# Start of the FFN's Strassen section: a side buffer for one up-weight half, earlier reload of the up buffer, and a new order of preparation and B22 work in the first steps

A Trainium2 kernel in Tile, reviewed for correctness before it was run.

## The reference

~~~python
import jax, jax.numpy as jnp
from jax import lax
import numpy as np
D_MODEL = 1024
BATCH = 1
SEQ = 1024
DEPTH = 1
CHUNK = 128
GM_GROUPS = 8
GM_WIDTH = 512
GM_GROUP_DIM = GM_WIDTH // GM_GROUPS
N_HEADS = 8
N_KV_HEADS = 2
HEAD_DIM = 64
Q_PER_KV = N_HEADS // N_KV_HEADS
Q_WIDTH = N_HEADS * HEAD_DIM
KV_WIDTH = N_KV_HEADS * HEAD_DIM
WINDOW = 128
BLOCK = 128
N_BRANCH = 2
D_FF = ((-(-8 * D_MODEL // 3) + 255) // 256) * 256
IN_WIDTH = 2 * GM_WIDTH + Q_WIDTH + 2 * KV_WIDTH + N_BRANCH * D_MODEL
N_MOD = 6
EPS = 1e-6
NEG_INF = -1e30
kernel_name = "hybrid_gmlp_swa_alibi_adaln_encoder"
def rmsnorm(x, gain):
    xf = x.astype(jnp.float32)
    y = xf * lax.rsqrt(jnp.mean(xf * xf, axis=-1, keepdims=True) + EPS)
    return (y * gain.astype(jnp.float32)).astype(x.dtype)
def alibi_slopes():
    h = jnp.arange(1, N_HEADS + 1, dtype=jnp.float32)
    return jnp.exp2(-8.0 * h / N_HEADS)
def gmlp_branch(u, v, v_gain, w_s, b_s):
    b, s, _ = u.shape
    u = jax.nn.gelu(u)
    v = rmsnorm(jax.nn.gelu(v), v_gain)
    v = v.reshape(b, s // CHUNK, CHUNK, GM_GROUPS, GM_GROUP_DIM)
    mixed = jnp.einsum('gts,bnsgc->bntgc', w_s, v) + b_s.T[None, None, :, :, None]
    return u * mixed.reshape(b, s, GM_WIDTH)
def window_attention_branch(q, k, v, q_gain, k_gain, sink):
    b, s, _ = q.shape
    nb = s // BLOCK
    q = rmsnorm(q.reshape(b, s, N_HEADS, HEAD_DIM), q_gain)
    k = rmsnorm(k.reshape(b, s, N_KV_HEADS, HEAD_DIM), k_gain)
    v = v.reshape(b, s, N_KV_HEADS, HEAD_DIM)
    qb = q.reshape(b, nb, BLOCK, N_KV_HEADS, Q_PER_KV, HEAD_DIM)
    def band(t):
        tp = jnp.pad(t, ((0, 0), (BLOCK, BLOCK), (0, 0), (0, 0)))
        tp = tp.reshape(b, nb + 2, BLOCK, N_KV_HEADS, HEAD_DIM)
        return jnp.concatenate([tp[:, :-2], tp[:, 1:-1], tp[:, 2:]], axis=2)
    kb, vb = band(k), band(v)
    logits = jnp.einsum('bnqkgd,bnskd->bnkgqs', qb, kb).astype(jnp.float32) * (HEAD_DIM ** -0.5)
    qi = jnp.arange(BLOCK)[:, None]
    kj = jnp.arange(3 * BLOCK)[None, :]
    dist = jnp.abs(kj - BLOCK - qi)
    kpos = jnp.arange(nb)[:, None] * BLOCK - BLOCK + jnp.arange(3 * BLOCK)[None, :]
    valid = (dist <= WINDOW)[None] & ((kpos >= 0) & (kpos < s))[:, None, :]
    slopes = alibi_slopes().reshape(N_KV_HEADS, Q_PER_KV)
    bias = -slopes[:, :, None, None] * dist.astype(jnp.float32)[None, None]
    logits = jnp.where(valid[None, :, None, None], logits + bias[None, None], NEG_INF)
    sink_logit = jnp.broadcast_to(
        sink.astype(jnp.float32).reshape(1, 1, N_KV_HEADS, Q_PER_KV, 1, 1),
        logits.shape[:-1] + (1,))
    probs = jax.nn.softmax(jnp.concatenate([logits, sink_logit], axis=-1), axis=-1)[..., :-1]
    out = jnp.einsum('bnkgqs,bnskd->bnqkgd', probs.astype(vb.dtype), vb)
    return out.reshape(b, s, Q_WIDTH)
def hybrid_layer(x, c, w_ada, b_ada, norm1_g, w_in, gm_v_g, gm_w_s, gm_b_s,
                 q_norm_g, k_norm_g, attn_sink, w_a, w_b, w_o, norm2_g,
                 w_ffn_in, w_ffn_out):
    mod = jax.nn.silu(c) @ w_ada + b_ada
    sh1, sc1, gt1, sh2, sc2, gt2 = jnp.split(mod[:, None, :], N_MOD, axis=-1)
    h = rmsnorm(x, norm1_g) * (1.0 + sc1) + sh1
    z = h @ w_in
    cuts = np.cumsum([GM_WIDTH, GM_WIDTH, Q_WIDTH, KV_WIDTH, KV_WIDTH, D_MODEL]).tolist()
    u, v, q, k, va, gate_a, gate_b = jnp.split(z, cuts, axis=-1)
    a_out = gmlp_branch(u, v, gm_v_g, gm_w_s, gm_b_s) @ w_a
    b_out = window_attention_branch(q, k, va, q_norm_g, k_norm_g, attn_sink) @ w_b
    merged = jax.nn.sigmoid(gate_a) * a_out + jax.nn.sigmoid(gate_b) * b_out
    x = x + gt1 * (merged @ w_o)
    h2 = rmsnorm(x, norm2_g) * (1.0 + sc2) + sh2
    f_gate, f_up = jnp.split(h2 @ w_ffn_in, 2, axis=-1)
    x = x + gt2 * ((jax.nn.silu(f_gate) * f_up) @ w_ffn_out)
    return x
def setup_inputs(seed: int = 0) -> dict:
    key = jax.random.key(seed)
    ks = jax.random.split(key, 20)
    f32 = jnp.float32
    def nrm(k, shape, scale):
        return jax.random.normal(k, shape, f32) * scale
    def gain(k, shape):
        return 1.0 + 0.02 * jax.random.normal(k, shape, f32)
    L, D = DEPTH, D_MODEL
    return {
        "x": nrm(ks[0], (BATCH, SEQ, D), 1.0),
        "c": nrm(ks[1], (BATCH, D), 1.0),
        "w_ada": nrm(ks[2], (L, D, N_MOD * D), 0.5 * D ** -0.5),
        "b_ada": nrm(ks[3], (L, N_MOD * D), 0.02),
        "norm1_g": gain(ks[4], (L, D)),
        "w_in": nrm(ks[5], (L, D, IN_WIDTH), D ** -0.5),
        "gm_v_g": gain(ks[6], (L, GM_WIDTH)),
        "gm_w_s": nrm(ks[7], (L, GM_GROUPS, CHUNK, CHUNK), CHUNK ** -0.5),
        "gm_b_s": gain(ks[8], (L, GM_GROUPS, CHUNK)),
        "q_norm_g": gain(ks[9], (L, HEAD_DIM)),
        "k_norm_g": gain(ks[10], (L, HEAD_DIM)),
        "attn_sink": nrm(ks[11], (L, N_HEADS), 0.5),
        "w_a": nrm(ks[12], (L, GM_WIDTH, D), GM_WIDTH ** -0.5),
        "w_b": nrm(ks[13], (L, Q_WIDTH, D), Q_WIDTH ** -0.5),
        "w_o": nrm(ks[14], (L, D, D), D ** -0.5),
        "norm2_g": gain(ks[15], (L, D)),
        "w_ffn_in": nrm(ks[16], (L, D, 2 * D_FF), D ** -0.5),
        "w_ffn_out": nrm(ks[17], (L, D_FF, D), D_FF ** -0.5),
    }
def reference(x, c, w_ada, b_ada, norm1_g, w_in, gm_v_g, gm_w_s, gm_b_s,
              q_norm_g, k_norm_g, attn_sink, w_a, w_b, w_o, norm2_g,
              w_ffn_in, w_ffn_out):
    for l in range(DEPTH):
        x = hybrid_layer(x, c, w_ada[l], b_ada[l], norm1_g[l], w_in[l], gm_v_g[l],
                         gm_w_s[l], gm_b_s[l], q_norm_g[l], k_norm_g[l], attn_sink[l],
                         w_a[l], w_b[l], w_o[l], norm2_g[l], w_ffn_in[l], w_ffn_out[l])
    return x
_drawn_inputs = setup_inputs
def setup_inputs(seed=0):
    import zlib
    import numpy as np
    out = dict(_drawn_inputs(seed))
    spreads = {}
    factors = {'b_ada': 2.792,
     'norm1_g': 8.0,
     'gm_v_g': 8.0,
     'gm_b_s': 8.0,
     'q_norm_g': 8.0,
     'k_norm_g': 8.0,
     'attn_sink': 8.0,
     'norm2_g': 8.0}
    for name, (base, spread) in spreads.items():
        noise = np.random.default_rng([zlib.crc32(name.encode()), seed]).standard_normal(out[name].shape)
        drawn = base * np.exp(spread * noise) if base else spread * noise
        out[name] = __import__('jax').numpy.asarray(drawn.astype(out[name].dtype))
    for name, factor in factors.items():
        out[name] = (out[name] * factor).astype(out[name].dtype)
    return out
~~~

## The kernel before

This version passed the check below.

Parts that the change does not touch are left out, as marked.

~~~python
from contextlib import ExitStack
import concourse.bass as bass
import concourse.tile as tile
from concourse import mybir
from concourse.masks import make_identity
from concourse._compat import with_exitstack
F32 = mybir.dt.float32
F32R = mybir.dt.float32r
BF16 = mybir.dt.bfloat16
AF = mybir.ActivationFunctionType
ALU = mybir.AluOpType
AX = mybir.AxisListType
PSUM = bass.MemoryType.PSUM
P = 128
D = 1024
S = 1024
KT = D // P
HALF = 512
NT = HALF // P
NB = S // P
GW = 512
GROUPS = 8
HD = 64
NH = 8
NKV = 2
QPK = NH // NKV
DFF = 2816
NF = DFF // P
EPS = 1e-6
NEG = -1e30
UNIT = 1024
FA, FB, FC = 2, 1, 4
PLAIN_GATES = 2
# ... lines 34 to 56 left out
):
# ... lines 58 to 70 left out
    V, A, G, T = (Engine(e) for e in (nc.vector, nc.scalar, nc.gpsimd, nc.tensor))
    pool = lambda name, bufs=1, **kw: tc.tile_pool(name=name, bufs=bufs, **kw)
# ... lines 73 to 78 left out
    dram = ctx.enter_context(tc.tile_pool(name="dram", bufs=1, space=bass.MemoryType.DRAM))
# ... lines 80 to 84 left out
    def mm_bank():
        return psum.tile([P, 512], F32, tag="mm", name=nm("mm"))
    def at_bank():
        return psum.tile([P, 512], F32, tag="at", name=nm("at"))
    def tmp(dt=F32):
        return t2.tile([P, 512], dt, tag="t2", name=nm("t2"))
    def stream(tag):
        return t2.tile([P, 512], F32, tag=tag, name=nm(tag), bufs=2)
    def midt(dt, shape):
        return mid.tile([P, 2048], dt, tag="mid", name=nm("mid")).rearrange(
            "p (a b) -> p a b", a=shape
        )
    def hid():
        return hpool.tile([P, 2048], F32R, tag="h", name=nm("h")).rearrange(
            "p (a b) -> p a b", a=4
        )
    def sm(n, name):
        return small.tile([P, n], F32, tag=name, name=nm(name))
# ... lines 103 to 106 left out
    def after(ins, prev):
        if prev is not None:
            tc.add_manual_dep(
# ... lines 110 to 113 left out
    def raw_unit(src):
        r = wpool.tile([P, UNIT], F32, tag="raw", name=nm("raw"))
        load(r, src)
        return r
    def unit(src, eng=None, raw=None):
        r = raw if raw is not None else raw_unit(src)
        h = wpool.tile([P, UNIT], F32R, tag="wh", name=nm("wh"))
        l = wpool.tile([P, UNIT], F32R, tag="wl", name=nm("wl"))
# ... lines 122 to 128 left out
    ident = const.tile([P, P], F32, tag="ident", name="ident")
    make_identity(nc, ident)
    identr = const.tile([P, P], F32R, tag="identr", name="identr")
    V.tensor_copy(identr, ident)
    ones = const.tile([P, P], F32, tag="ones", name="ones")
    V.memset(ones, 1.0)
    zeros = const.tile([P, P], F32R, tag="zeros", name="zeros")
    V.tensor_scalar(zeros, ones, 0.0, None, op0=ALU.mult)
    nhalf = const.tile([P, 16], F32, tag="nhalf", name="nhalf")
    V.memset(nhalf, -0.5)
    epsc = const.tile([P, 1], F32, tag="epsc", name="epsc")
    V.memset(epsc, EPS)
    cc = const.tile([P, 72], F32, tag="cc", name="cc")
    bada, g1c, g2c, bsT = cc[:, :48], cc[:, 48:56], cc[:, 56:64], cc[:, 64:72]
    base = const.tile([P, 48], F32, tag="base", name="base")
    def load_cond():
        crow = wpool.tile([P, UNIT], F32, tag="raw", name="crow")[0:1, :]
# ... lines 146 to 156 left out
    mod = const.tile([P, 48], F32, tag="mod", name="mod")
    acc_mod = const.tile([P, 48], F32, tag="acc_mod", name="acc_mod")
# ... lines 159 to 187 left out
    x1d = dram.tile([D, S], F32, tag="x1d", name="x1d")
    hd = dram.tile([2, D, HALF], F32, tag="hd", name="hd")
    cd = dram.tile([P, D], F32, tag="cd", name="cd")
    pd = dram.tile([2, KT, 2, P, HALF], F32, tag="pd", name="pd")
    md = dram.tile([2, PLAIN_GATES * P, HALF], F32, tag="md", name="md")
    NP = NF // 2
    wS = dram.tile([NP, P, 4 * HALF], F32, tag="wS", name="wS")
    tA = dram.tile([NP, P, 4 * HALF], F32, tag="tA", name="tA")
    tB = dram.tile([NP, P, 4 * HALF], F32, tag="tB", name="tB")
# ... lines 197 to 199 left out
    silu_c = apool.tile([P, D], F32, tag="silu_c", name="silu_c")
    rows = apool.tile([P, GW + 2 * HD + NH], F32, tag="rows", name="rows")
    vgain, gq, gk = rows[:, :GW], rows[:, GW : GW + HD], rows[:, GW + HD : GW + 2 * HD]
    sinkb = rows[:, GW + 2 * HD :]
    gqk = apool.tile([P, HD], F32, tag="gqk", name="gqk")
    nsink = apool.tile([P, NH], F32, tag="nsink", name="nsink")
    bias = apool.tile([P, NH, 384], BF16, tag="bias", name="bias")
# ... lines 207 to 225 left out
    kbuf = apool.tile([P, 2, NKV, 5 * P], F32R, tag="kbuf", name="kbuf")
# ... lines 227 to 246 left out
    def ss_tile():
        return small.tile([P, 640], F32, tag="ss", name=nm("ss"), bufs=1)
    rcol = [const.tile([P, 5], F32, tag=f"rcol{i}", name=f"rcol{i}") for i in range(4)]
# ... lines 250 to 256 left out
    def modulate(src, rb, k, sc, sh, hH, hL, dst):
# ... lines 258 to 261 left out
        V.scalar_tensor_tensor(out=hL, in0=dst, scalar=shift, in1=hH.bitcast(F32),
                               op0=ALU.add, op1=ALU.subtract)
    def split(src, dh, dl, eng=None):
        A.copy(dh, src)
        (eng or V).tensor_tensor(dl, src, dh.bitcast(F32), op=ALU.subtract)
    def kv_norms(banks, n):
        ms = sm(10, "kms")
# ... lines 269 to 282 left out
    def v_tile(ps):
        vt = attp.tile([P, 2, P], F32R, tag="vt", name=nm("vt"), bufs=5)
# ... lines 285 to 295 left out
    def k_transpose(i, kds):
# ... lines 297 to 304 left out
        A.copy(kbuf[:, 0, :, cols], src)
        V.tensor_tensor(kbuf[:, 1, :, cols], src, kbuf[:, 0, :, cols].bitcast(F32), op=ALU.subtract)
    def q_norm(q):
        qq = tmp()
# ... lines 309 to 318 left out
    def q_split(q):
        q3 = q.rearrange("p (h d) -> p h d", d=HD)
        out = []
        for g in range(2):
            qg = q3[:, g * 4 : g * 4 + 4, :]
            qhl = attp.tile([P, 512], F32R, tag="pt", name=nm("qhl"), bufs=6)
# ... lines 325 to 335 left out
    def window(b, koff):
        lo = max(b - 1, 0)
        hi = min(b + 1, NB - 1)
        return lo - koff, hi - lo + 1, (lo - b + 1) * P
    act = [None]
    def scores(b, koff, kv, qs):
# ... lines 342 to 346 left out
        for j in range(QPK):
# ... lines 348 to 351 left out
            lb = attp.tile([P, 384], F32, tag="lb", name=nm("lb"), bufs=8)[:, :n]
            V.tensor_tensor_reduce(
                out=lb, in0=ps[:, :n], in1=bias[:, h, c0 : c0 + n], op0=ALU.add,
                op1=ALU.min, scale=-1.0, scalar=nsink[:, h : h + 1], accum_out=nmx[:, j : j + 1],
            )
            lbs.append(lb)
# ... lines 358 to 371 left out
    def transposed(lbs):
        pts = []
        for c in range(0, lbs[0].shape[-1], P):
# ... lines 375 to 377 left out
            pH = attp.tile([P, 512], F32R, tag="pt", name=nm("pH"), bufs=6)
            pL = attp.tile([P, 512], F32R, tag="pt", name=nm("pL"), bufs=6)
# ... lines 380 to 382 left out
    def values(b, koff, kv, pts, vts, i, oH, oL):
        lo = window(b, koff)[0]
        po = at_bank()
        for sb, pt in enumerate(pts):
            vt = vts[lo + sb]
            for e in range(2):
                T.matmul(po, vt[:, kv, :], pt[e], start=sb + e == 0,
                         stop=sb == len(pts) - 1 and e == 1)
        rows = slice(kv * HD, (kv + 1) * HD)
        rest = slice((1 - kv) * HD, (2 - kv) * HD)
# ... lines 393 to 397 left out
    EARLY = 6
# ... lines 399 to 401 left out
    def open_ffn():
# ... lines 403 to 405 left out
        for part in range(2):
            t = fp.tile([P, 2048], F32R, tag=f"b22{'hl'[part]}", name=nm("first"))
            firsts[part] = t
    def first_unit(i):
        r = raw_unit(w_gate[EARLY - 2 + i])
        h, l = (firsts[p][:, i * UNIT : (i + 1) * UNIT] for p in range(2))
        A.copy(h, r)
        V.tensor_tensor(l, r, h.bitcast(F32), op=ALU.subtract)
        return h, l
    halo_v = {}
# ... lines 416 to 448 left out
    def half(hf):
        base = hf * NT
        koff = 0 if hf == 0 else NT - 1
        if hf == 0:
# ... lines 453 to 469 left out
            keep_going(total, identr, zeros, 18)
            ss = ss_tile()
            sqs = [midt(F32, 1)[:, 0, :] for _ in range(3)]
            for k in range(KT):
# ... lines 474 to 485 left out
            wq, wk = ([wpool.tile([P, UNIT], F32R, tag=x, name=nm(x)) for x in ("wh", "wl")]
# ... lines 487 to 507 left out
        for k in range(KT):
            if hf == 0:
# ... lines 510 to 523 left out
                for w, w0 in lows:
                    V.tensor_tensor(w[1], w0, w[0].bitcast(F32), op=ALU.subtract)
                lows = []
                A.activation(h4, x[:, HALF:], AF.Identity, bias=sh)
                A.activation(x[:, HALF:], x[:, HALF:], AF.Identity, bias=sh)
                if k == 0:
                    A.copy(wk[0], wk0)
                    rb = ss_tile()
                    A.copy(rb[:, :HALF], rp[0])
                    A.copy(rb[:, HALF:], rp[1])
                    kbk.append(at_bank())
                    kps = [kbk[t // 2][:, (t % 2) * 256 : (t % 2 + 1) * 256] for t in range(nkv)]
                G.tensor_tensor(hl4[:, KT + k, :], x[:, HALF:], h4.bitcast(F32), op=ALU.subtract)
                src = w_kv[1] if k == 4 else w_q[(k + 1) // 2] if k % 2 and k < KT - 1 else None
                if src is not None:
                    raw = raw_unit(src)
                    w_next = [wpool.tile([P, UNIT], F32R, tag=x, name=nm(x)) for x in ("wh", "wl")]
# ... lines 541 to 543 left out
                V.scalar_tensor_tensor(out=hL[k // 4][:, k % 4, :], in0=x[:, :HALF], scalar=sh,
                                       in1=hH[k // 4][:, k % 4, :].bitcast(F32),
                                       op0=ALU.add, op1=ALU.subtract)
                if k == 0:
                    ada_dot(r[:, 0, :], SC1 + k + 1)
# ... lines 549 to 575 left out
            q_parts = [(qps[t], sts[t], wq, oq, 512, True, True) for t in range(NT)]
            k_parts = [(kps[t], ksts[t], wk, ok, 256, hf == 1 or t == 4, hf == 1 or t % 2 or t == 4)
                   for t in range(nkv)]
            for group in ((q_parts, k_parts) if hf == 1 and k == 4 else (q_parts + k_parts,)):
                if hf == 0:
                    if k == 4:
# ... lines 582 to 588 left out
                for e, part in passes:
                    for ps, st, w, o, n, first, last in part:
                        for e1 in ((0, 1) if e is None else (e,)):
                            T.matmul(ps, st[e1 // 2], w[e1 % 2][:, o : o + n],
                                     start=k + e1 == 0 and first,
                                     stop=bool(k == KT - 1 and e1 == 2 and last))
            if k % 2 == 1 and k < KT - 1:
                wq = wq_next
        in_order[0] = False
        if hf == 0:
# ... lines 599 to 603 left out
            for q in range(3):
                n = min(3, KT - 3 * q)
                store(hd[0, 3 * q * P : (3 * q + n) * P, :].rearrange("(a p) t -> p a t", p=P),
                      xt3[q][:, 0, : n * 640].rearrange("p (a t) -> p a t", t=640)[:, :, :HALF])
# ... lines 608 to 618 left out
        for b in range(3):
            w = 512 if hf == 0 and b < 2 else 256
            r = attp.tile([P, 512], F32, tag="pt", name=nm("kraw"), bufs=6)
            (V.tensor_copy if b % 2 else A.copy)(r[:, :w], kbk[b][:, :w])
# ... lines 623 to 636 left out
        due = [0]
        def prepare(eng=G):
            if srcs:
                units.append(unit(srcs.pop(0), eng))
        def begin_unit():
            r = raw_unit(srcs.pop(0))
            h, l = (wpool.tile([P, UNIT], F32R, tag=x, name=nm(x)) for x in ("wh", "wl"))
            A.copy(h, r)
            units.append((h, l))
            return lambda: V.tensor_tensor(l, r, h.bitcast(F32), op=ALU.subtract)
        def prepare_due():
            for _ in range(due[0]):
                prepare()
            due[0] = 0
        def gate_part(wg, pg, ks):
# ... lines 652 to 659 left out
        def u_filler(k, ts):
# ... lines 661 to 668 left out
            if k == KT - 1:
                for t in ts:
                    (V.tensor_copy if t % 2 else A.copy)(ut[:, t, :], ups[t])
            if k % 2 and ts[-1] == NT - 1:
                due[0] += 1
        def gate_filler(i, ks):
            if ks[0] == 0:
                gates0.append(mm_bank())
            gate_part(units[4 + i], gates0[i], ks)
            if ks[-1] == KT - 1 and i < 2:
                due[0] += 1
        fillers = [(u_filler, k, (t, t + 1)) for k in range(KT) for t in (0, 2)]
# ... lines 681 to 698 left out
        kdt = mid.tile([P, 2048], F32, tag="mid", name=nm("kd")).rearrange(
# ... lines 700 to 724 left out
        for t in range(NT):
# ... lines 726 to 737 left out
            if t == 0:
                for i in range(2, nkv, 2):
                    turn_k(i, min(2, nkv - i))
            if t < 2:
                prepare(V)
        vgs = [tmp() for _ in range(NT)]
        vr = sm(NT, "vr")
# ... lines 745 to 780 left out
        for t, vg in enumerate(vgs):
# ... lines 782 to 784 left out
            V.scalar_tensor_tensor(
                out=vL[:, :, cs], in0=v3, scalar=vr[:, t : t + 1], in1=vH[:, :, cs].bitcast(F32),
                op0=ALU.mult, op1=ALU.subtract)
        end_unit()
        for t in range(NT):
# ... lines 790 to 792 left out
        fill(99)
        prepare()
        ws = units[8]
        for gp in range(GROUPS // 2):
            pg = at_bank()
            for e in range(2):
                g = 2 * gp + e
                wc = slice(g * P, (g + 1) * P)
                mm3(pg[:, e * 256 : (e + 1) * 256], (ws[0][:, wc], ws[1][:, wc]),
                    (vH[:, g, :], vL[:, g, :]), True, True)
            for e in range(2):
# ... lines 804 to 813 left out
        sgs = [gate_act(pg) for pg in gates0]
        prepare()
        for ct in range(4):
            pt = at_bank()
# ... lines 818 to 825 left out
        for d in range(KT):
            if hf == 1 or d < 2:
                in_order[0] = True
            if d + 2 < KT and hf == 0:
                wabs.append(unit(w_ab[d + 2]))
            elif d + 2 < KT:
# ... lines 832 to 841 left out
            else:
                gate_sums(PLAIN_GATES, 1)
                gate_high(PLAIN_GATES, 1)
            if hf == 1 and d < 2:
                for t, h, q in tokens_raw[2 * d : 2 * d + 2]:
                    load(t, hd[h, q * HALF : (q + 1) * HALF, :].rearrange("(a p) t -> p a t", p=P))
            wab = wabs[d]
            ms = []
            for j, (o, br) in enumerate(((512, (oH, oL)), (0, (gH, gL)))):
                pb = mm_bank()
                for k in range(4):
                    kc = slice(o + k * P, o + (k + 1) * P)
                    mm3(pb, (wab[0][:, kc], wab[1][:, kc]),
                        (br[0][:, k, :], br[1][:, k, :]), k == 0, k == 3)
                if hf == 0 and (d, j) == (4, 1):
                    col_rstd(ssn, NT, rcol[1])
                if hf == 0 and (d, j) == (5, 0):
                    rb = spread(rcol[1], NT)
                if d < PLAIN_GATES:
# ... lines 861 to 878 left out
            if d < 4:
                if d == 0:
                    ssn = ss_tile()[:, :HALF]
                    xs = [midt(F32, 4), midt(F32, 4)]
                    for q in range(2):
# ... lines 884 to 900 left out
    Q = HALF
    def fpt(name):
        return fps[0].tile([P, 2048], F32R, tag=name, name=nm(name)).rearrange("p (a b) -> p a b", a=4)
    def split_low(src, h, l):
        V.tensor_tensor(l, src, h.bitcast(F32), op=ALU.subtract)
    def split2(src, h, l):
        A.copy(h, src)
        split_low(src, h, l)
    def pool_dma(dst, src):
        nc.gpsimd.dma_start(dst, src)
    def dma(dst, src):
        nc.sync.dma_start(dst, src)
    def wtiles(n=UNIT):
        h = wpool.tile([P, UNIT], F32R, tag="wh", name=nm("wh"))
        l = wpool.tile([P, UNIT], F32R, tag="wl", name=nm("wl"))
# ... lines 916 to 918 left out
    def tokens_begin():
# ... lines 920 to 924 left out
        def low(name, src, k):
            h, l = gblk[name]
            V.tensor_tensor(l[:, k, :], src[:, k, :], h[:, k, :].bitcast(F32), op=ALU.subtract)
        def t1_sum(k):
            V.tensor_tensor(x0[:, k, :], m0[:, k, :], x0[:, k, :], op=ALU.subtract)
            A.copy(t1h[:, k, :], x0[:, k, :])
        def t2_sum(k):
# ... lines 932 to 935 left out
        def t34_sum(q, k):
            m = (m0, m1)[q]
            V.scalar_tensor_tensor(out=m[:, k, :], in0=x0[:, k, :], scalar=shift(k + 4 * q),
                                   in1=m[:, k, :], op0=ALU.subtract, op1=ALU.subtract)
        def t34_split(name, m, k):
            if k == 0:
                gblk[name] = (midt(F32R, 4), midt(F32R, 4))
            A.copy(gblk[name][0][:, k, :], m[:, k, :])
        def b22_low(k):
            V.scalar_tensor_tensor(out=b22l[:, k, :], in0=x1[:, k, :], scalar=shift(k + 4),
                                   in1=b22h[:, k, :].bitcast(F32), op0=ALU.add, op1=ALU.subtract)
        for k in range(5):
            if k < 4:
# ... lines 949 to 967 left out
    GD = range(PLAIN_GATES, KT)
# ... lines 969 to 976 left out
    def gate_sums(d, u):
        if d < KT:
            if not gsum:
                gsum.append(fps[0].tile([P, UNIT], F32, tag="ru", name="gsum"))
            w, g, r = gsum[0], ga_raw[d], gb_raw[d]
            if u == 1:
                V.tensor_tensor(w[:, Q:], r[:, :Q], r[:, Q:], op=ALU.add)
                V.scalar_tensor_tensor(out=w[:, :Q], in0=w[:, Q:], scalar=-1.0, in1=g[:, :Q],
                                       op0=ALU.mult, op1=ALU.subtract)
            else:
                V.tensor_tensor(w[:, Q:], g[:, :Q], r[:, :Q], op=ALU.add)
                V.tensor_tensor(w[:, :Q], g[:, Q:], w[:, :Q], op=ALU.subtract)
                load_gb(d + 1)
    def gate_source(d, u):
# ... lines 991 to 1000 left out
    STEPS = ((0, 0, "B11", "a", True), (0, 1, "B21", "b", True), (1, 0, "T2", "a", False),
             (1, 1, "T1", "c", True), (2, 1, "T3", "a", False), (2, 0, "B22", "c", False),
             (3, 0, "T4", "a", False))
    def multiply(w, part, t, o, first):
        for k in range(4):
# ... lines 1006 to 1008 left out
            for j, (p, q) in enumerate(((h, x), (h, y), (l, x))):
                T.matmul(o, p, q, start=first and k + j == 0, stop=k == 3 and j == 2,
                         skip_group_check=True)
    def gate_products(hH, hL):
# ... lines 1013 to 1029 left out
        for d in GD:
            banks = {}
            for i, (u, part, t, b, first) in enumerate(STEPS):
# ... lines 1033 to 1069 left out
                if d == KT - 1:
                    if i == 2:
                        mH, mL = [hid(), hid()], [hid(), hid()]
                    if 2 <= i < 6:
                        for k in range(2 * i - 4, min(2 * i - 2, KT - 1)):
                            split(merged[0][k // 4][:, k % 4, :], mH[k // 4][:, k % 4, :],
                                  mL[k // 4][:, k % 4, :])
# ... lines 1077 to 1104 left out
    def out_projection(hf, m, m_next):
# ... lines 1106 to 1111 left out
        else:
            out = [[midt(F32R, 4), midt(F32R, 4)] for _ in range(2)]
            cond = midt(F32, 2)[:, 0, :]
            load(cond, cd)
        ss = ss_tile()[:, :HALF]
        def second_norm(k):
            xk = stream("hs")
# ... lines 1119 to 1121 left out
        for d in range(KT):
# ... lines 1123 to 1127 left out
            elif d == KT - 1:
                raw1 = raw_unit(w_gate[1])
                raw2.append(raw_unit(w_gate[2]))
            if hf == 1 and d == 6:
                early.append(unit(w_gate[0], V))
            in_order[0] = hf == 0 and d < 2 or hf == 1 and d > 5
            if hf == 1 and d in (2, 5):
                early.append(first_unit(d // 3))
            xr = stream("xs")
# ... lines 1137 to 1142 left out
            if hf == 1:
                if d == 0:
                    col_rstd(sums[0], NT, rcol[2])
                elif d == 1:
                    rb = spread(rcol[2], NT)
                for k in ((), (0,), (1, 2), (3,), (4, 5), (6,), (7,), ())[d]:
                    second_norm(k)
            else:
                ada_next((0, 0, 2, 2, 2, 2, 0, 0)[d], cond)
                split(m_next[d // 4][:, d % 4, :], out[0][d // 4][:, d % 4, :],
                      out[1][d // 4][:, d % 4, :])
            x1 = tmp() if hf == 0 else x1B[d // 4][:, d % 4, :]
            V.scalar_tensor_tensor(out=x1, in0=pw, scalar=mod[:, GT1 + d : GT1 + d + 1], in1=xr,
                                   op0=ALU.mult, op1=ALU.add)
            sumsq(x1, d == 0, ss)
            store(x1d[d * P : (d + 1) * P, hf * HALF : (hf + 1) * HALF], x1)
            if hf == 1 and d == KT - 1:
                early.append(unit(None, V, raw1))
        in_order[0] = False
        sums.append(ss)
        if hf == 0:
            return out
    half(0)
    m = gate_products(*half(1))
    m = out_projection(0, *m)
    out_projection(1, m, None)
    fp = fps[0]
    B11, B21 = ((h2[0][0][q], h2[0][1][q]) for q in range(2))
    T1, T2 = ((fpt(f"{n}h"), fpt(f"{n}l")) for n in ("tt1", "tt2"))
    RG, RU, U = {}, {}, {}
    def gate_raw(f):
        r = wpool.tile([P, UNIT], F32, tag="raw", name=nm("raw"))
        dma(r, w_gate[f])
        return r
    def load_gate(f):
        if f < NF:
            RG[f] = gate_raw(f)
        else:
            fetch(f - NF)
    def load_up(f):
        if f < NF:
            RU[f] = ups[f % 2]
            dma(RU[f], w_up[f])
    def prep(f, u, part):
        g, r = RG[f], RU.get(f)
        if part == 0:
            if u == 1:
                V.tensor_tensor(ws[:, Q:], r[:, :Q], r[:, Q:], op=ALU.add)
                V.scalar_tensor_tensor(out=ws[:, :Q], in0=ws[:, Q:], scalar=-1.0, in1=g[:, :Q],
                                       op0=ALU.mult, op1=ALU.subtract)
            elif u == 2:
                V.tensor_tensor(ws[:, Q:], g[:, :Q], r[:, :Q], op=ALU.add)
                V.tensor_tensor(ws[:, :Q], g[:, Q:], ws[:, :Q], op=ALU.subtract)
            U[f, u] = wtiles(UNIT if u < 3 else Q)
            A.copy(U[f, u][0], (g, ws, ws, r[:, Q:])[u])
            return
        h, l = U[f, u]
        V.tensor_tensor(l, (g, ws, ws, r[:, Q:])[u], h.bitcast(F32), op=ALU.subtract)
        if u == 2:
            load_gate(f + 3)
        if u == 3:
            load_up(f + 2)
    BLK = {"B11": B11, "B21": B21, "T1": T1, "T2": T2}
    banks, keep, hidden = {}, {}, {}
    def product(f, i):
        u, part, t, b, first = STEPS[i]
        t = BLK[t]
        if first:
            banks[f, b] = mm_bank() if b == "a" and f % 6 > 1 else at_bank()
        multiply(U[f, u], part, t, banks[f, b], first)
    def hidden_tiles(f):
        e, t = divmod(f, 2)
        if e not in hidden:
            hidden[e] = [mid.tile([P, 2048], F32, tag="mid", name=nm("hid"))]
        o = hidden[e][0]
        return [o[:, i * Q : (i + 1) * Q] for i in (2 * t, 2 * t + 1)]
    def evict(f, i):
        a, b, c = (banks.get((f, x)) for x in "abc")
        e, t = divmod(f, 2)
        if i == 0:
            keep[f, "s"] = stream("hs") if f in (4, 5) else tmp()
            A.copy(keep[f, "s"], a)
        elif i == 1:
            s = keep[f, "s"]
            V.tensor_tensor(s, b, s, op=ALU.add)
            A.activation(s, s, AF.Silu)
        elif i == 2:
            keep[f, "v"] = hidden_tiles(f)[0] if f == 1 else stream("xs")
            A.copy(keep[f, "v"], a)
        elif i == 3:
            keep[f, "c"] = hidden_tiles(f)[1] if f == 1 else stream("xs")
# ... lines 1234 to 1249 left out
    def hidden_sums(f):
        e, t = divmod(f, 2)
        if t == 0:
            hidden[e].append(mid.tile([P, 2048], F32, tag="mid", name=nm("hid")))
# ... lines 1254 to 1256 left out
        if t == 0:
            later.append(lambda: V.tensor_tensor(d[0], b[0], b[1], op=ALU.subtract))
            return
        pool_dma(tA[e], o)
        later.append(lambda: V.scalar_tensor_tensor(out=d[1], in0=d[0], scalar=-1.0, in1=b[3],
                                                    op0=ALU.mult, op1=ALU.subtract))
        later.append(lambda: V.tensor_tensor(d[2], b[3], b[1], op=ALU.subtract))
        later.append(lambda: (V.scalar_tensor_tensor(out=d[3], in0=d[1], scalar=-1.0, in1=b[2],
                                                     op0=ALU.mult, op1=ALU.subtract),
                              pool_dma(tB[e], n)))
    wo_raw = {}
    def load_out(e):
        wo_raw[e] = mid.tile([P, 2048], F32, tag="mid", name=nm("wo"))
        for t in range(2):
            pool_dma(wo_raw[e][:, t * UNIT : (t + 1) * UNIT], w_out[2 * e + t])
    def out_sums(e, part):
        w = wo_raw[e]
        a11, a21, a12, a22 = (w[:, i * Q : (i + 1) * Q] for i in range(4))
        out, a, b = ((a22, a21, a22), (a21, a11, a21), (a11, a22, a11), (a12, a11, a12))[part]
        V.tensor_tensor(out, a, b, op=ALU.add)
        if part == 3:
            pool_dma(wS[e], w)
    X0, X1 = x1B
    SHA = lambda k: mod[:, SH2 + k : SH2 + k + 1]
# ... lines 1281 to 1284 left out
    def low(src, t, k):
        V.tensor_tensor(t[1][:, k, :], src, t[0][:, k, :].bitcast(F32), op=ALU.subtract)
    def t1_sum(k):
        V.tensor_tensor(X0[:, k, :], h2m[0][:, k, :], X0[:, k, :], op=ALU.subtract)
        A.copy(T1[0][:, k, :], X0[:, k, :])
    def t2_sum(k):
# ... lines 1291 to 1293 left out
    def t34_sum(q, k):
        m = h2m[q][:, k, :]
        V.scalar_tensor_tensor(out=m, in0=X0[:, k, :], scalar=SHA(k + 4 * q), in1=m,
                               op0=ALU.subtract, op1=ALU.subtract)
        A.copy(BLK[("T3", "T4")[q]][0][:, k, :], m)
    def b22_low(k):
        t = BLK["B22"]
        V.scalar_tensor_tensor(out=t[1][:, k, :], in0=X1[:, k, :], scalar=SHA(k + 4),
                               in1=t[0][:, k, :].bitcast(F32), op0=ALU.add, op1=ALU.subtract)
    def b22_high(k):
        A.activation(BLK["B22"][0][:, k, :], X1[:, k, :], AF.Identity, bias=SHA(k + 4))
    def chain_12(rb):
        for k in range(4):
            chain.append(lambda k=k: scaled(X0, k, k, rb))
            chain.append(lambda k=k: t1_sum(k))
            chain.append(lambda k=k: scaled(X1, k, k + 4, rb))
            if k:
                chain.append(lambda k=k: low(X0[:, k - 1, :], T2, k - 1))
            chain.append(lambda k=k: low(X0[:, k, :], T1, k))
            chain.append(lambda k=k: t2_sum(k))
        chain.append(lambda: low(X0[:, 3, :], T2, 3))
    def chain_rest():
        def new_block(name):
            BLK[name] = (midt(F32R, 4), midt(F32R, 4))
        BLK["B22"] = (fpt("b22h"), fpt("b22l"))
        for name, q in (("T3", 0), ("T4", 1)):
            for k in range(4):
                chain.append(lambda k=k, q=q, name=name: (k or new_block(name), t34_sum(q, k)))
                if k:
                    chain.append(lambda k=k, q=q, name=name:
                                 low(h2m[q][:, k - 1, :], BLK[name], k - 1))
            chain.append(lambda q=q, name=name: low(h2m[q][:, 3, :], BLK[name], 3))
    def run_chain(n):
        for _ in range(n):
            if chain:
                chain.pop(0)()
    AHEAD = {(2, 0): 1, (3, 0): 1, (3, 1): 1, (4, 0): 1, (4, 1): 1}
    FIRST = {(0, 3): (4, (), 0), (1, 3): (4, (), 0), (0, 2): (0, range(4), 0), (1, 2): (2, (), 1),
             (0, 4): (2, (), 1), (0, 5): (2, (), 0), (1, 4): (2, (), 2), (1, 5): (0, (), 2),
             (0, 6): (0, (), 2), (1, 6): (0, (), 2)}
    order = [(0, 1), (0, 2), (1, 1), (1, 2), (0, 3), (1, 3)]
    order += [(f, u) for f in range(2, NF) for u in range(1 if f < EARLY else 0, 4)]
    steps = list(FIRST) + [(f, i) for f in range(2, NF) for i in range(2 if f < EARLY else 0, 7)]
    place = {fu: n for n, fu in enumerate(order)}
    parts = [(fu, p) for fu in order for p in range(2)]
    done = [0]
    def prepare(to, n=99):
        while n and done[0] < min(len(parts), 2 * to + 2):
            (f, u), p = parts[done[0]]
            prep(f, u, p)
            done[0] += 1
            n -= 1
    def out_row(e, t, d):
        return w_out[2 * e + t][:, d * Q : (d + 1) * Q]
    def blk(x, i):
        return lambda e: x[e][:, i * Q : (i + 1) * Q]
    OUT = (
        (lambda e: out_row(e, 0, 0), blk(tA, 0), 1, True),
        (lambda e: out_row(e, 1, 0), blk(tA, 2), 1, False),
        (blk(wS, 1), blk(tB, 2), 0, True),
        (lambda e: out_row(e, 1, 1), blk(tB, 3), 0, False),
        (blk(wS, 3), blk(tB, 0), 1, True),
        (blk(wS, 0), blk(tB, 1), 1, False),
        (blk(wS, 2), blk(tA, 3), 1, False),
    )
    work = [(i, e) for i in range(7) for e in range(NP)]
    raws, ready = {}, {}
    outp = []
    def fetch(n):
        if n < len(work):
            i, e = work[n]
            if outp:
                r = outp[0].tile([P, UNIT], F32, tag="raw2", name=nm("raw2"))
            else:
                r = wpool.tile([P, UNIT], F32, tag="raw", name=nm("raw"))
            raws[n] = r
            dma(r[:, :Q], OUT[i][0](e))
            dma(r[:, Q:], OUT[i][1](e))
    def split_step(n):
        if n < len(work):
            if n % 5 < 3:
                ready[n] = wtiles()
            else:
                ready[n] = [outp[0].tile([P, UNIT], F32R, tag=f"o{x}", name=nm(f"o{x}"), bufs=2)
                            for x in "hl"]
            split2(raws[n], *ready[n])
    with tc.manual_schedule():
        U[4, 0], U[5, 0], U[0, 0], U[1, 0] = early
        buf = mid.tile([P, 2048], F32, tag="mid", name=nm("ws"))
        ws, ups = buf[:, :UNIT], (buf[:, UNIT:], fp.tile([P, UNIT], F32, tag="ru", name="ru"))
        g3 = gate_raw(3)
        load_gate(0)
        load_up(0)
        load_up(1)
        product(0, 0)
        U[2, 0] = wtiles()
        split2(raw2[0], *U[2, 0])
        evict(0, 0)
        load_gate(1)
        product(0, 1)
        col_rstd(sums[1], NT, rcol[3])
        evict(0, 1)
        U[3, 0] = wtiles()
        split2(g3, *U[3, 0])
        load_gate(2)
        product(1, 0)
        rb = spread(rcol[3], NT)
        evict(1, 0)
        prepare(0, 1)
        chain_12(rb)
        for f in range(1, EARLY):
            for i in range(2):
                if (f, i) == (1, 0):
                    continue
                product(f, i)
                run_chain(3)
                evict(f, i)
                prepare(2, AHEAD.get((f, i), 0))
        run_chain(99)
        chain_rest()
        for f, i in steps:
            product(f, i)
            u = place[f, STEPS[i][0]]
            if (f, i) == (NF - 1, 4):
                split_step(0)
            copies = f > 1 and i in (0, 2, 3)
            if copies:
                evict(f, i)
            if f < 2:
                ops, rows, n = FIRST[f, i]
                copies = i == 2
                if copies:
                    evict(f, i)
                for k in range(2) if i == 3 else ():
                    b22_high(2 * f + k)
                for k in rows:
                    b22_low(k)
                prepare(99, n)
                run_chain(ops)
            else:
                prepare(u + 2, 2 if i == 6 or f < EARLY else 1)
            if not copies:
                evict(f, i)
            if i == 6:
                hidden_sums(f)
            elif f > 2:
                run_later(1)
            if f >= EARLY:
                e, p = divmod(7 * (f - EARLY) + i, 10)
                if e < NP and p == 0:
                    load_out(e)
                if e < NP and p == 5:
                    later.extend(lambda e=e, p=p: out_sums(e, p) for p in range(4))
            if (f, i) == (NF - 1, 5):
                split_step(1)
        ffn_ctx.close()
        outp.append(ctx.enter_context(pool("outp", 9)))
        run_later(99)
        for n in range(3, 12):
            fetch(n)
        for n in range(2, 4):
            split_step(n)
        acc = [[None, None], [None, None]]
        c1, e7, e4 = (midt(F32, 4) for _ in range(3))
        def load_acc(q, hf):
            acc[q][hf] = midt(F32, 4)
            pool_dma(acc[q][hf], x1d[q * HALF : (q + 1) * HALF, hf * HALF : (hf + 1) * HALF]
                .rearrange("(a p) t -> p a t", p=P))
        def put(q, hf, d, cs=slice(0, Q)):
            (dma if (q, hf) == (0, 1) else pool_dma)(
                outT[(4 * q + d) * P : (4 * q + d + 1) * P, hf * HALF + cs.start : hf * HALF + cs.stop],
                acc[q][hf][:, d, cs])
        def finish(i, d, bank, cs=slice(0, Q)):
# ... lines 1467 to 1477 left out
            elif i == 4:
                V.tensor_tensor(e4[:, d, :], e4[:, d, :], bank, op=ALU.subtract)
            elif i == 5:
                last5[d] = tmp()
# ... lines 1482 to 1504 left out
        def step_mm(n, d, cs=slice(0, Q)):
# ... lines 1506 to 1509 left out
            for j, (p, q) in enumerate(((0, 0), (0, 1), (1, 0))):
                T.matmul(sets[b][d][:, cs], w[p][:, ds], w[q][:, ts], start=first and e + j == 0,
                         stop=e == NP - 1 and j == 2, skip_group_check=True)
        sets = {}
        for n, (i, e) in enumerate(work):
            _, _, b, first = OUT[i]
            if e == 0 and first:
                sets[b] = [at_bank() if b else mm_bank() for _ in range(4)]
            last = n == len(work) - 1
# ... lines 1519 to 1530 left out
            if n == 6:
                dma(cond, cd)
            if 8 <= n < 24 and n % 2 == 0:
                r = wpool.tile([P, UNIT], F32, tag="raw", name=nm("raw"))
                dma(r, w_ada2[GT2 - GT1 + n // 2 - 4])
                gt2.append(r)
            if n > 11 and n % 2 == 0 and gt2:
                ada_late(gt2.pop(0), GT2 + n // 2 - 6, cond)
                if n == 26:
# ... lines 1540 to 1550 left out
            if e < 4:
                finish_rest(i - 1, e)
            if i == 6 and 4 <= e < 8:
                second_row(e - 4)
def _layout(inputs):
# ... lines 1556 to 1571 left out
    out = {
# ... lines 1573 to 1589 left out
        "w_gate": ft(w_f[:, :2816]),
        "w_up": ft(w_f[:, 2816:]),
        "w_out": a["w_ffn_out"][0].reshape(22, 128, 1024),
    }
    return {k: np.ascontiguousarray(v) for k, v in out.items()}
def kernel(**inputs):
# ... lines 1596 to 1602 left out
    for name, a in _layout(inputs).items():
        arrays[f"in_{name}_dram"] = a
        args.append(nc.dram_tensor(f"in_{name}_dram", a.shape, _mybir.dt.from_np(a.dtype), kind="ExternalInput").ap())
    args.append(nc.dram_tensor("out_0_dram", (1024, 1024), _mybir.dt.float32, kind="ExternalOutput").ap())
# ... lines 1607 to 1612 left out
~~~

## The change

The change lets the up-weight for `f = 2` load sooner. The half of `w_up[0]` that unit (0, 3) needs is fetched on its own into the idle `ss` slot, so `ups[0]` is free once unit (0, 2) has been formed. `load_up(2)` therefore moves from unit (0, 3) to unit (0, 2). In the steps for `f < 2`, one weight part is prepared first, then the block chain runs, then the B22 high and low halves, then any remaining weight part, so that the operands the next products need come earlier.

~~~diff
--- before.py
+++ after.py
@@ -1169,8 +1169,9 @@
     fp = fps[0]
     B11, B21 = ((h2[0][0][q], h2[0][1][q]) for q in range(2))
     T1, T2 = ((fpt(f"{n}h"), fpt(f"{n}l")) for n in ("tt1", "tt2"))
     RG, RU, U = {}, {}, {}
+    a22 = []
     def gate_raw(f):
         r = wpool.tile([P, UNIT], F32, tag="raw", name=nm("raw"))
         dma(r, w_gate[f])
         return r
@@ -1193,15 +1194,15 @@
             elif u == 2:
                 V.tensor_tensor(ws[:, Q:], g[:, :Q], r[:, :Q], op=ALU.add)
                 V.tensor_tensor(ws[:, :Q], g[:, Q:], ws[:, :Q], op=ALU.subtract)
             U[f, u] = wtiles(UNIT if u < 3 else Q)
-            A.copy(U[f, u][0], (g, ws, ws, r[:, Q:])[u])
+            A.copy(U[f, u][0], (g, ws, ws, a22[0] if f == 0 else r[:, Q:])[u])
             return
         h, l = U[f, u]
-        V.tensor_tensor(l, (g, ws, ws, r[:, Q:])[u], h.bitcast(F32), op=ALU.subtract)
+        V.tensor_tensor(l, (g, ws, ws, a22[0] if f == 0 else r[:, Q:])[u], h.bitcast(F32), op=ALU.subtract)
         if u == 2:
             load_gate(f + 3)
-        if u == 3:
+        if u == 3 and f or (f, u) == (0, 2):
             load_up(f + 2)
     BLK = {"B11": B11, "B21": B21, "T1": T1, "T2": T2}
     banks, keep, hidden = {}, {}, {}
     def product(f, i):
@@ -1327,9 +1328,9 @@
         for _ in range(n):
             if chain:
                 chain.pop(0)()
     AHEAD = {(2, 0): 1, (3, 0): 1, (3, 1): 1, (4, 0): 1, (4, 1): 1}
-    FIRST = {(0, 3): (4, (), 0), (1, 3): (4, (), 0), (0, 2): (0, range(4), 0), (1, 2): (2, (), 1),
+    FIRST = {(0, 3): (4, (), 0), (1, 3): (4, (0, 1), 0), (0, 2): (0, (2, 3), 0), (1, 2): (2, (), 1),
              (0, 4): (2, (), 1), (0, 5): (2, (), 0), (1, 4): (2, (), 2), (1, 5): (0, (), 2),
              (0, 6): (0, (), 2), (1, 6): (0, (), 2)}
     order = [(0, 1), (0, 2), (1, 1), (1, 2), (0, 3), (1, 3)]
     order += [(f, u) for f in range(2, NF) for u in range(1 if f < EARLY else 0, 4)]
@@ -1398,8 +1399,10 @@
         load_gate(2)
         product(1, 0)
         rb = spread(rcol[3], NT)
         evict(1, 0)
+        a22.append(ss_tile()[:, :Q])
+        dma(a22[0], w_up[0][:, Q:])
         prepare(0, 1)
         chain_12(rb)
         for f in range(1, EARLY):
             for i in range(2):
@@ -1423,14 +1426,15 @@
                 ops, rows, n = FIRST[f, i]
                 copies = i == 2
                 if copies:
                     evict(f, i)
-                for k in range(2) if i == 3 else ():
-                    b22_high(2 * f + k)
+                prepare(99, min(n, 1))
+                run_chain(ops)
                 for k in rows:
+                    b22_high(k)
+                for k in range(4) if (f, i) == (0, 2) else ():
                     b22_low(k)
-                prepare(99, n)
-                run_chain(ops)
+                prepare(99, n - 1)
             else:
                 prepare(u + 2, 2 if i == 6 or f < EARLY else 1)
             if not copies:
                 evict(f, i)
~~~

## The check

The check is the build for the chip, then a run in the instruction-level simulator with its race detector on. The run must end, and the outputs must be finite and agree with the reference within bounds. The ways it can end:

A. it passes
B. a data race: two accesses to the same memory (SBUF, PSUM or DRAM) that nothing orders, a PSUM bank conflict among them
C. a semaphore race: a wait that different increments can meet, or an increment or clear that is not ordered with a wait and can change what the wait sees
D. deadlock or hang: instructions wait on each other for ever, whether the build finds the cycle, the simulator stops, or the run times out
E. NaN or inf turns up in an output or on the way
F. wrong values: finite, but they differ from the reference by more than the check allows
G. a read of memory that was never written or still holds another tile's data, or an access out of bounds
H. the build refuses the kernel: no space, an operand or instruction that the hardware rules do not allow, or a check of the builder such as low-precision accumulation
I. the chip stops the program with an error

## The review, before the run

Order of risk: the preparation counts, the weight slots, the reused `ss` slot, the `ups` reload, the B22 ordering.

**Preparation counts (least trusted).** The `f < 2` branch now calls `prepare(99, min(n, 1))` and later `prepare(99, n - 1)`. The loop in `prepare` is `while n and done[0] < min(len(parts), 2 * to + 2)`, with `n -= 1` in the body. For n = 1 the calls get 1 and 0. For n = 2 they get 1 and 1. For n = 0 they get 0 and -1. A value of -1 is true and only moves further from zero, so the only stop is the limit.

With `to = 99` the limit is min(len(parts), 200). `order` has 6 + 4·3 + 16·4 = 82 units, so `parts` has 164 entries and the limit is 164.

The first entry of `steps` is (0, 3), and `FIRST[0, 3]` is `(4, (), 0)`, so n = 0 there. Before it, `prepare(0, 1)` does one part and the five `AHEAD` entries do five more. So `done[0]` is 6 and units (0,1), (0,2) and (1,1) exist. The second call at (0, 3) then emits the remaining 158 parts, which is 79 units, before product (1, 3) is traced.

**Weight slots.** Each unit takes a `wh` and a `wl` tile from `wtiles`. `UNIT` fp32 columns are 4 KiB per partition, so 79 pairs come to 632 KiB. A partition has 224 KiB (the Trainium skill, "SBUF — State Buffer"), so the tags must recycle.

A slot recycles only after the products that read its tile. Those products stand later in this manual schedule. PE could at best run (1,3), (0,2) and (1,2), freeing U[0,1] and U[1,1].

Product (0, 4) reads T3. T3's last rows come from the `run_chain(4)` at (1, 3), whose `A.copy` is queued on ACT behind the blocked weight copies. The copies wait for products, and the products wait for ACT work behind the copies. That is a slot deadlock, which the build finds.

The same burst also reaches `load_gate(22)` and beyond, which calls `fetch(0)`. That reads `tA` in DRAM before `hidden_sums` is traced to write it. This is a second fault in the same run of parts, but the `wh`/`wl` slots run out many units earlier.

**`ss` slot.** The tag has one buffer. Its previous tile is `sums[1]`, whose last reader `col_rstd(sums[1], NT, rcol[3])` is earlier in the code. `spread` cannot hold this slot: in `out_projection(1, ...)` its result lives while `ss` is still accumulating, and that version built. Safe.

**`a22` shape and timing.** `w_up[0][:, Q:]` is 128×512 and the slice is 512 of 640 fp32 columns. It is appended before the first `prep` of `f == 0`, so the eager `a22[0]` in the tuple does not fail. Safe.

**`ups` reload.** `u == 3 and f or (f, u) == (0, 2)` loads `ups[0]` once for f = 2, and (1, 3) still loads `ups[1]` for f = 3. Unit (0, 2) reads `r[:, :Q]` in part 0, before the reload in part 1, and unit (0, 3) now reads only `a22`. Tile orders the reload DMA after the reads. Safe.

**B22 order.** High rows 0 and 1 come at (1, 3), rows 2 and 3 at (0, 2), then all four low rows. Every `b22_low(k)` follows its `b22_high(k)`, and product (0, 5) is the first reader. The `b22h`/`b22l` slots were freed by the early products of f = 4 and 5. Safe.

**PSUM and semaphores.** Accumulation starts and stops and the bank choice in `product` are unchanged, and Tile generates the semaphores. Numerics are the same sums.

The repair would be to clamp the second count, `max(n - 1, 0)`, or to test `n > 0` in the loop.

Chances: A 3, B 1, C 0, D 90, E 0, F 1, G 2, H 3, I 0.
Forecast: D.

## The result

The version deadlocked.

~~~text
DeadlockException: Deadlock detected!
Tile wh_1152_6029 (needed by I-6031, InstTensorCopy from kernel.py::66) is waiting for a slot of tag 'wh' of pool 'wpool' (bufs=3); all of that tag's slots are held by wh_1130_5889, wh_1147_6019, wh_1150_6025.
If the tiles on a line above must be live at the same time, raise bufs= for their tag or give some of them another tag.
  line 1611, in kernel: with _tile.TileContext(nc) as tc:
~~~

## The repair

A later version passed the same check. Against the failing version:

~~~diff
--- before.py
+++ after.py
@@ -1427,19 +1427,19 @@
                 copies = i == 2
                 if copies:
                     evict(f, i)
                 prepare(99, min(n, 1))
                 run_chain(ops)
                 for k in rows:
                     b22_high(k)
                 for k in range(4) if (f, i) == (0, 2) else ():
                     b22_low(k)
-                prepare(99, n - 1)
+                prepare(99, max(n - 1, 0))
             else:
                 prepare(u + 2, 2 if i == 6 or f < EARLY else 1)
             if not copies:
                 evict(f, i)
             if i == 6:
                 hidden_sums(f)
             elif f > 2:
                 run_later(1)
             if f >= EARLY:
~~~

## Why

**The fault.** The `f < 2` branch ends with `prepare(99, n - 1)`, and `prepare` loops on `while n and done[0] < min(len(parts), 2 * to + 2):` with `n -= 1`. A count of 0 stops at once. A count of -1 is true and never reaches zero, so only the limit stops it.

`len(parts)` is 2 · (6 + 12 + 64) = 164 and `2 * to + 2` is 200, so the limit is 164. The first step is (0, 3), with `FIRST` entry `(4, (), 0)`. There n = 0, so the two calls get `min(0, 1)` = 0 and -1. Six parts were done before, so 158 parts are written at that point. The old `prepare(99, n)` wrote none there.

**The slots.** The message gives `wh` three slots. Before the burst they hold U[0,1], U[0,2] and U[1,1]. Their last readers are products (0, 2), (0, 5) and (1, 2), all written after the burst. The burst asks for U[1,2], U[0,3], U[1,3] and so on. PE can run (1, 3), (0, 2) and (1, 2), which frees two slots for U[1,2] and U[0,3]. U[1,3] is the third.

**Matching the tool's tiles.** This reads the first number of a tile name as the `nm` counter and the second as one counter over tiles and instructions.
- From `wh_1147_6019` to `wh_1150_6025` are six ids: wh, wl, copy, subtract, a raw tile and its DMA. That fits U[1,2], whose part 1 calls `load_gate(4)`, followed by U[0,3].
- From `wh_1150_6025` to `wh_1152_6029` are four: wh, wl, copy, subtract. That fits U[0,3], which loads nothing, followed by U[1,3], which forms no sums. The copy of U[1,3] is then 6031, the `I-6031` of the message.
- Counting `nm` calls on from U[0,2] as 1130, through its `wl` tile, the raw tile of `load_gate(3)`, the six banks, the two `hs` streams, the `wh`/`wl` pair of U[1,1], b22h, b22l and the two T3 blocks, reaches 1147 for U[1,2]. So `wh_1130_5889` is U[0,2].

**Who waits for whom.** In code order the waiter, the copy into U[1,3], stands in step (0, 3). The readers that release the three holders come later: (0, 4) and (0, 5) for U[0,2], (1, 4) and (1, 5) for U[1,2], (0, 6) for U[0,3].

ACT waits at the copy for a slot. Product (0, 4) needs the row-3 `A.copy` of T3, traced by `run_chain(4)` at (1, 3). It also adds into the bank that `evict(0, 2)` must copy out first, again with `A.copy`. Both copies stand behind the waiter on ACT, so PE stops at (0, 4) and no slot comes free.

**The repair.** `prepare(99, max(n - 1, 0))` makes the two calls add up to n again: 0+0, 1+0 or 1+1. This cures the fault, since the unwanted parts are no longer written. `bufs` is untouched. The `a22` buffer, the earlier `load_up(2)`, the new `FIRST` rows and the B22 order stay in the version that passed, so by themselves they do not cause a deadlock.

**Not settled.** That `tc.manual_schedule()` holds each engine to code order is inferred from the deadlock. The counts assume that the lines left out, such as `scaled` and `t2_sum`, make no named tile; the exact match supports this. What the rest of the burst would have done is not run.

## On a chip

The build raised the exception, so this version yields no program to run on a chip. By the tool message the slots cannot be assigned in the order written. If that order were forced onto the engines, ACT and PE would wait on each other for ever; this is inferred from the code and not run.

## The review in hindsight

The review named the cause and the right letter. The deciding step was to put real values into the split count: "For n = 0 they get 0 and -1. A value of -1 is true and only moves further from zero, so the only stop is the limit." It then found the first step with n = 0 and listed which units already held slots.

Its statement that PE could at best run (1, 3), (0, 2) and (1, 2) matches the holders in the message: two burst units and U[0,2].

The size argument, 632 KiB against 224 KiB, shows that slots must be reused, which is all the review drew from it; reuse is not in itself a deadlock. The deciding argument is that three units were live and U[0,2] is released only by product (0, 5), whose predecessor (0, 4) needs ACT work written after the burst. The review had most of this, but gave one of the two ACT links: it named T3 and left out `evict(0, 2)`.

Its second fault, `fetch(0)` reading `tA` before it is written, was not reached by any run.

## What to carry to other kernels

When one counted call is split into two, put every value of the count through both halves, zero first; a loop that tests `while n` treats -1 as no limit. When preparation moves ahead of its consumers, count the live tiles of the tag against its slots. Then check, under `tc.manual_schedule()`, that the product that releases one of them needs nothing that the waiting copy holds up: nothing written after it on its engine, and nothing written on another engine after work that waits for the copy.
